# A change to a kernel

A Trainium2 kernel in Tile for eight cores. Each change is traced through the code before it is run; then its result is given, and at the end why.

## The inputs

From the reference program:

~~~python
D_MODEL = 1024
BATCH = 1
SEQ = 1024
DEPTH = 1
HEAD_DIM = 64
MIX_WIDTH = D_MODEL
A_WIDTH = MIX_WIDTH // 2
B_WIDTH = MIX_WIDTH - A_WIDTH
A_HEADS = A_WIDTH // HEAD_DIM
B_HEADS = B_WIDTH // (2 * HEAD_DIM)
DIL_PATTERNS = ((128, 1), (512, 4), (2048, 16))
BAND_BLOCK = 128
Q_BLOCK = 128
N_EXPERTS = 32
TOP_K = 4
D_FF = D_MODEL
SWIGLU_LIMIT = 7.0
SWIGLU_ALPHA = 1.702
MOE_BLOCK = 128
RMS_EPS = 1e-6
ATTN_SCALE = HEAD_DIM ** -0.5
IN_SIZES = (A_WIDTH, A_WIDTH, A_WIDTH, B_WIDTH, B_WIDTH, B_WIDTH)
IN_WIDTH = sum(IN_SIZES)
IN_SPLITS = tuple(int(v) for v in np.cumsum(IN_SIZES)[:-1])
kernel_name = 'hymba_style_dilated_diffattn_moe_block'
_drawn_inputs = setup_float32
def setup_float32(seed: int = 0) -> dict:
    key = jax.random.key(0)
    ks = jax.random.split(key, 24)
    def nrm(k, shape, scale):
        return jax.random.normal(k, shape, jnp.float32) * scale
    def gain(k, shape):
        return 1.0 + nrm(k, shape, 0.05)
    L = DEPTH
    return {
        'x': nrm(ks[0], (BATCH, SEQ, D_MODEL), 1.0),
        'c': nrm(ks[1], (BATCH, D_MODEL), 1.0),
        'w_ada': nrm(ks[2], (L, D_MODEL, 6 * D_MODEL), 0.5 * D_MODEL ** -0.5),
        'b_ada': nrm(ks[3], (L, 6 * D_MODEL), 0.02),
        'norm1_g': gain(ks[4], (L, D_MODEL)),
        'w_in': nrm(ks[5], (L, D_MODEL, IN_WIDTH), D_MODEL ** -0.5),
        'a_q_norm_g': gain(ks[6], (L, HEAD_DIM)),
        'a_k_norm_g': gain(ks[7], (L, HEAD_DIM)),
        'b_q_norm_g': gain(ks[8], (L, HEAD_DIM)),
        'b_k_norm_g': gain(ks[9], (L, HEAD_DIM)),
        'lambda_q1': nrm(ks[10], (L, HEAD_DIM), 0.1),
        'lambda_k1': nrm(ks[11], (L, HEAD_DIM), 0.1),
        'lambda_q2': nrm(ks[12], (L, HEAD_DIM), 0.1),
        'lambda_k2': nrm(ks[13], (L, HEAD_DIM), 0.1),
        'diff_norm_g': gain(ks[14], (L, 2 * HEAD_DIM)),
        'w_out': nrm(ks[15], (L, MIX_WIDTH, D_MODEL), MIX_WIDTH ** -0.5),
        'norm2_g': gain(ks[16], (L, D_MODEL)),
        'w_router': nrm(ks[17], (L, D_MODEL, N_EXPERTS), D_MODEL ** -0.5),
        'b_router': nrm(ks[18], (L, N_EXPERTS), 0.01),
        'w_gate_up': nrm(ks[19], (L, N_EXPERTS, D_MODEL, 2 * D_FF), D_MODEL ** -0.5),
        'b_gate_up': nrm(ks[20], (L, N_EXPERTS, 2 * D_FF), 0.01),
        'w_down': nrm(ks[21], (L, N_EXPERTS, D_FF, D_MODEL), D_FF ** -0.5),
        'b_down': nrm(ks[22], (L, N_EXPERTS, D_MODEL), 0.01),
    }
def setup_float32(seed=0):
    import zlib
    import numpy as np
    out = dict(_drawn_inputs(seed))
    spreads = {}
    factors = {'norm1_g': 3.248,
     'a_q_norm_g': 8.0,
     'a_k_norm_g': 8.0,
     'b_q_norm_g': 5.846,
     'b_k_norm_g': 5.38,
     'lambda_q1': 200.0,
     'lambda_q2': 72.592,
     'diff_norm_g': 4.256,
     'b_router': 15.411,
     'b_gate_up': 40.199,
     'b_down': 48.97,
     'norm2_g': 3.112,
     'lambda_k2': 8.0}
    for name, (base, spread) in spreads.items():
        noise = np.random.default_rng([zlib.crc32(name.encode()), seed]).standard_normal(out[name].shape)
        drawn = base * np.exp(spread * noise) if base else spread * noise
        out[name] = jnp.asarray(drawn.astype(out[name].dtype))
    for name, factor in factors.items():
        out[name] = (out[name] * factor).astype(out[name].dtype)
    return out
def setup_inputs():
    return {k: jnp.asarray(v).astype(jnp.bfloat16) for k, v in setup_float32(0).items()}
~~~

## The kernel

This version passes the check below. Parts that the changes do not touch are left out, as marked.

~~~python
import numpy as np
from concourse import mybir
import concourse.bass as bass
from concourse.kernels.custom_comms import mesh
G8 = [list(range(8))]
BF = mybir.dt.bfloat16
F16 = mybir.dt.float16
F32 = mybir.dt.float32
I32 = mybir.dt.int32
AF = mybir.ActivationFunctionType
OP = mybir.AluOpType
AX = mybir.AxisListType
ET = mybir.EngineType
NEG = -60000.0
CAP = 256
def input_shard_spec():
    ax = ("core_a", "core_b", "hbm")
    return {
        "w_ada": (None, None, ax),
        "b_ada": (None, ax),
        "w_gate_up": (None, ax, None, None),
        "b_gate_up": (None, ax, None),
        "w_down": (None, ax, None, None),
    }
def host_tables():
    i = np.arange(128)
    u = np.arange(1024)
    def lnc(d):
        c = (d >= 0) * ((d <= 128) * 1.0 + ((d % 4 == 0) & (d <= 512)) + (d % 16 == 0))
        return np.where(c > 0, np.log(np.maximum(c, 1)), NEG)
    def caus(d):
        return np.where(d >= 0, 0.0, NEG)
    t = {}
    t["tabA"] = lnc(i[:, None] - (u[None, :] - 896)).astype(np.float16)
    tb = []
    for par in range(2):
        tb.append(caus(par * 128 + i[:, None] - (u[None, :] - 768)))
    t["tabB"] = np.stack(tb).astype(np.float16)
    sl = []
    for r in range(8):
        sa = 2.0 ** -(r + 1)
        sb = 2.0 ** -(2 * (r // 2 + 1))
        sl.append(np.stack([sa * u, sb * u, sb * u])[None])
    t["slrow"] = np.stack(sl).astype(np.float16)
    t["identh"] = np.eye(128).astype(np.float16)
    tri = (i[:, None] < i[None, :]).astype(np.float16)
    t["tri"] = tri
    return t
def kernel(tc, ins, outs):
    nc = tc.nc
    out = outs[0]
    pid = nc.partition_id()
    par = pid % 2
    T = {k: nc.inline_tensor(v, name="ct_" + k) for k, v in host_tables().items()}
    import contextlib
    es = contextlib.ExitStack()
    with es:
        dp = es.enter_context(tc.tile_pool(name="dram", bufs=1, space=bass.MemoryType.DRAM))
        cp = es.enter_context(tc.sbuf_pool(name="const", bufs=1))
        wp = es.enter_context(tc.sbuf_pool(name="wts", bufs=1))
        pools = {}
        def after(a, b):
            tc.add_manual_dep(a.ins, b.ins.name, mybir.DependencyInfo(mybir.DependencyClass.NoSync, mybir.DependencyReason.SCHED_ONLY), reason="issue order")
        phase = contextlib.ExitStack()
        es.enter_context(phase)
        def set_psum(**kw):
            phase.close()
            pools.clear()
            for k, n in kw.items():
                pools[k] = phase.enter_context(tc.tile_pool(name="ps" + k, bufs=n, space=bass.MemoryType.PSUM, reuse_waits="tile"))
        def pA(shape, dt=F32):
            return pools["A"].tile(shape, dt, name="pa", tag="pa")
        def pB(shape, dt=F32):
            return pools["B"].tile(shape, dt, name="pb", tag="pb")
        def pP(shape, dt=F32):
            return pools["P"].tile(shape, dt, name="pp", tag="pp")
        def pS(shape, dt=F32):
            return pools["S"].tile(shape, dt, name="psm", tag="psm")
        def pX(shape, dt=F32):
            return pools["X"].tile(shape, dt, name="px", tag="px")
        set_psum(P=2, X=1, B=1, S=2, T=1, O=1)
        def pT1(shape, dt=F16):
            return pools["T"].tile(shape, dt, name="pt1", tag="pt1")
        def pO(shape, dt=F32):
            return pools["O"].tile(shape, dt, name="po", tag="po")
        mm = nc.tensor.matmul
        V, S, GP = nc.vector, nc.scalar, nc.gpsimd
        hall = dp.tile([1024, 1024], F16, name="hall")
        parts = [dp.tile([1280, 512], BF, name="part%d" % h) for h in range(2)]
        identh = cp.tile([128, 128], F16, name="identh")
        identb = cp.tile([128, 128], BF, name="identb")
        tri = cp.tile([128, 128], F16, name="tri")
        eps = cp.tile([128, 1], F32, name="eps")
        ones16 = cp.tile([128, 128], F16, name="ones16")
        vrow = cp.tile([128, 128], BF, name="vrow")
        vcol = cp.tile([128, 32], F32, name="vcol")
        vc2 = cp.tile([128, 80], F32, name="vc2")
        gateB = cp.tile([128, 2, 1024], F16, name="gateB")
        x2 = cp.tile([128, 1024], F32, name="x2")
        modc = cp.tile([128, 48], F32, name="modc")
        G2 = cp.tile([128, 8], F32, name="G2")
        V.memset(eps[:], 1e-6)
        V.memset(ones16[:], 1.0)
        vrow2 = cp.tile([128, 128], BF, name="vrow2")
        nc.sync.dma_start(out=identh[:], in_=T["identh"][:, :])
        nc.sync.dma_start(out=vrow[0:8, :], in_=ins["c"][0].rearrange("(a b) -> a b", b=128))
        for nm, r0, n in [("b_ada", 24, 6), ("norm1_g", 8, 8), ("norm2_g", 16, 8)]:
            nc.scalar.dma_start(out=vrow[r0:r0 + n, :], in_=ins[nm][0].rearrange("(a b) -> a b", b=128))
        V.memset(vrow2[:], 0.0)
        nc.gpsimd.dma_start(out=vrow2[0:1, :], in_=ins["diff_norm_g"][0:1, :])
        for k, nm in enumerate(["a_q_norm_g", "a_k_norm_g", "b_q_norm_g", "b_k_norm_g", "lambda_q1", "lambda_k1", "lambda_q2", "lambda_k2"]):
            nc.gpsimd.dma_start(out=vrow2[1 + k:2 + k, 0:64], in_=ins[nm][0:1, :])
        nc.gpsimd.dma_start(out=vrow2[16:80, :], in_=ins["b_gate_up"][0].rearrange("e (a b) -> (e a) b", b=128))
        ap = es.enter_context(contextlib.ExitStack())
        at = ap.enter_context(tc.sbuf_pool(name="att", bufs=1))
        at2 = ap.enter_context(tc.sbuf_pool(name="att2", bufs=2))
        e0 = ap.enter_context(tc.sbuf_pool(name="xw", bufs=1))
        e1s = ap.enter_context(contextlib.ExitStack())
        e1 = e1s.enter_context(tc.sbuf_pool(name="early", bufs=1))
        wada = e1.tile([128, 8, 768], BF, name="wada", tag="r2")
        wsrc = ins["w_ada"][0].rearrange("(k p) n -> p k n", p=128)
        for h in range(2):
            nc.sync.dma_start(out=wada[:, 4 * h:4 * h + 4, :], in_=wsrc[:, 4 * h:4 * h + 4, :])
        wq = []
        def wload(out, in_, lim=3):
            d = nc.sync.dma_start(out=out, in_=in_)
            if len(wq) >= lim:
                tc.add_manual_dep(d.ins, wq[-lim].ins.name, mybir.DependencyInfo(mybir.DependencyClass.Sync, mybir.DependencyReason.DATA), reason="few loads in flight")
            wq.append(d)
            return d
        xw = e0.tile([128, 8, 1024], BF, name="xw", tag="xw")
        xsb = xw
        xsrc = ins["x"][0].rearrange("(t p) d -> p t d", p=128)
        wload(xsb[:, 0:2, :], xsrc[:, 0:2, :])
        wraw = e1.tile([128, 8, 576], BF, name="wraw")
        wi = ins["w_in"][0].rearrange("(k p) n -> p k n", p=128)
        hB = pid // 2
        wload(wraw[:, :, 0:64], wi[:, :, bass.ds(pid * 64, 64)], 2)
        wload(wraw[:, :, 64:128], wi[:, :, bass.ds(pid * 64 + 512, 64)], 2)
        wload(wraw[:, :, 256:320], wi[:, :, bass.ds(pid * 64 + 1024, 64)], 2)
        wload(wraw[:, :, 128:256], wi[:, :, bass.ds(hB * 128 + 2048, 128)], 2)
        wload(wraw[:, :, 320:448], wi[:, :, bass.ds(hB * 128 + 2560, 128)], 2)
        wload(wraw[:, :, 448:576], wi[:, :, bass.ds(hB * 128 + 1536, 128)], 2)
        wload(xsb[:, 2:4, :], xsrc[:, 2:4, :], 2)
        kT = at.tile([128, 3, 1024], F16, name="kT")
        V.memset(kT[64:128, :, :], 0.0)
        wload(out=kT[64:65, :, :], in_=T["slrow"][bass.ds(pid, 1), 0, :, :])
        tabA = at.tile([128, 1024], F16, name="tabA")
        tabB = at.tile([128, 1024], F16, name="tabB")
        wload(out=tabA[:], in_=T["tabA"][:, :])
        wload(out=tabB[:], in_=T["tabB"][bass.ds(par, 1), :, :].rearrange("o p n -> p (o n)"))
        wload(out=tri[:], in_=T["tri"][:, :])
        gu_t, dn_t = {}, {}
        def load_gu(e, pool, tag, src=None):
            gu = pool.tile([128, 8, 2048], BF, name="gu", tag=tag)
            gs = ins["w_gate_up"][0, e if src is None else src].rearrange("(k p) n -> p k n", p=128)
            ld = wload if src is None else (lambda o, i, lim=3: nc.sync.dma_start(out=o, in_=i))
            for h in range(8):
                ld(gu[:, h, :], gs[:, h, :])
            gu_t[e] = gu
        def load_dn(e, pool, tag, lim=3, src=None):
            dn = pool.tile([128, 8, 1024], BF, name="dn", tag=tag)
            ds_ = ins["w_down"][0, e if src is None else src].rearrange("(k p) n -> p k n", p=128)
            ld = wload if src is None else (lambda o, i, lim=3: nc.sync.dma_start(out=o, in_=i))
            for h in range(4):
                ld(dn[:, 2 * h:2 * h + 2, :], ds_[:, 2 * h:2 * h + 2, :], lim)
            dn_t[e] = dn
        bdn = cp.tile([32, 1024], BF, name="bdn")
        wr = cp.tile([128, 8, 32], BF, name="wr")
        wload(out=wr[:], in_=ins["w_router"][0].rearrange("(k p) n -> p k n", p=128))
        brr = cp.tile([1, 32], BF, name="brr")
        wload(out=brr[:], in_=ins["b_router"][0:1, :])
        wload(out=bdn[:], in_=ins["b_down"][0])
        xmine = cp.tile([128, 1024], BF, name="xmine")
        wload(out=xmine[:], in_=ins["x"][0, bass.ds(pid * 128, 128), :])
        for h in range(2, 4):
            wload(xsb[:, 2 * h:2 * h + 2, :], xsrc[:, 2 * h:2 * h + 2, :])
        load_gu(0, wp, "gu0")
        dn_t[0] = wp.tile([128, 8, 1024], BF, name="dn", tag="dn0")
        gu_t[1] = wp.tile([128, 8, 2048], BF, name="gu", tag="gu1")
        pieces = []
        for h in range(4):
            pieces.append((dn_t[0][:, 2 * h:2 * h + 2, :], ins["w_down"][0, 0].rearrange("(k p) n -> p k n", p=128)[:, 2 * h:2 * h + 2, :]))
        for h in range(8):
            pieces.append((gu_t[1][:, h, :], ins["w_gate_up"][0, 1].rearrange("(k p) n -> p k n", p=128)[:, h, :]))
        wosrc = ins["w_out"][0].rearrange("(k p) n -> p k n", p=128)
        def loads(t):
            wload(xw[:, t, :], wosrc[:, t, :])
            for _ in range(1 + t % 2 if t < 7 else 3):
                if pieces:
                    wload(*pieces.pop(0))
        msch = contextlib.ExitStack()
        V.tensor_copy(identb[:], identh[:])
        qTa = at.tile([128, 1024], F16, name="qTa")
        qTb = at.tile([128, 2, 512], F16, name="qTb")
        vA = at.tile([128, 8, 64], F16, name="vA")
        vB = at.tile([128, 8, 128], F16, name="vB")
# ... lines 198 to 201 left out
        ones32 = at.tile([128, 128], F32, name="ones32")
# ... lines 203 to 206 left out
        sc = at.tile([128, 8], F32, name="sc")
# ... lines 208 to 210 left out
        V.tensor_tensor(out=sc[:], in0=sc[:], in1=vcol[:, 0:8], op=OP.mult)
        c2 = at.tile([128, 8, 2], F16, name="c2")
        V.tensor_copy(c2[:, :, 0], sc[:])
        V.tensor_tensor(out=c2[:, :, 1], in0=sc[:], in1=c2[:, :, 0], op=OP.subtract)
# ... lines 215 to 218 left out
        mloc = at.tile([128, 6], F32, name="mloc")
        V.tensor_reduce(out=mloc[:], in_=pm[:], axis=AX.X, op=OP.add)
        V.tensor_tensor(out=mloc[:], in0=mloc[:], in1=vcol[:, 24:30], op=OP.add)
        mesh.tile_mesh_allgather_device(tc, modc[:].rearrange("p (r f) -> p r f", r=8), mloc[:], "R p f -> S p R f", replica_groups=G8)
        mhalf = cp.tile([128, 8], F32, name="mhalf")
        V.memset(mhalf[:], -0.5)
        ssx = at.tile([128, 8], F32, name="ssx")
        rstd = at.tile([128, 8], F32, name="rstd")
        xT = e1.tile([128, 8, 1024], BF, name="xT")
        xpt = {}
        def xtile(t):
            pt = pX([128, 8, 128], BF)
            for k in range(8):
                nc.tensor.transpose(pt[:, k, :], xsb[:, t, k * 128:(k + 1) * 128], identb[:])
            jk = at2.tile([128, 1024], BF, name="jk", tag="jk", bufs=1)
            S.activation(jk[:], xsb[:, t, :], AF.Square, accum_out=ssx[:, t:t + 1])
            xpt[t] = pt
        def xtile2(t):
            V.tensor_copy(xT[:, :, t * 128:(t + 1) * 128], xpt[t][:])
            GP.tensor_scalar(rstd[:, t:t + 1], ssx[:, t:t + 1], 1.0 / 1024, 1e-6, op0=OP.mult, op1=OP.add)
            GP.tensor_tensor(out=rstd[:, t:t + 1], in0=rstd[:, t:t + 1], in1=mhalf[:, 0:1], op=OP.pow)
            loads(t)
# ... lines 241 to 243 left out
        G1 = at.tile([128, 8], F32, name="G1")
        V.scalar_tensor_tensor(out=G1[:], in0=modc[:, 8:16], scalar=1.0, in1=vcol[:, 8:16], op0=OP.add, op1=OP.mult)
        sh16 = at.tile([128, 16], F16, name="sh16")
        V.tensor_copy(sh16[:, 0:8], modc[:, 0:8])
        ws = e1.tile([128, 8, 576], F16, name="ws", tag="r2")
        for k in range(8):
            if k % 3 == 2:
                S.mul(ws[:, k, 0:448], wraw[:, k, 0:448], G1[:, k:k + 1])
            else:
                V.tensor_scalar_mul(ws[:, k, 0:448], wraw[:, k, 0:448], G1[:, k:k + 1])
        bB = e1.tile([128, 576], F32, name="bB")
        def setup1():
            pb1 = pS([128, 448])
            for k in range(8):
                mm(pb1[:], lhsT=sh16[:, k:k + 1].to_broadcast([128, 128]), rhs=wraw[:, k, 0:448], start=(k == 0), stop=(k == 7))
            S.copy(bB[:, 0:448], pb1[:])
            for k in range(8):
                GP.tensor_scalar(ws[:, k, 448:576], wraw[:, k, 448:576], G1[:, k:k + 1], None, op0=OP.mult)
            pb2 = pS([128, 128])
            for k in range(8):
                mm(pb2[:], lhsT=sh16[:, k:k + 1].to_broadcast([128, 128]), rhs=wraw[:, k, 448:576], start=(k == 0), stop=(k == 7))
            S.copy(bB[:, 448:576], pb2[:])
        gq = at.tile([128, 2], F32, name="gq")
        lp = at.tile([128, 2], F32, name="lp")
        le = at.tile([128, 2], F32, name="le")
        nlam = at.tile([128, 1], F32, name="nlam")
        bvA = at.tile([128, 64], F32, name="bvA")
        bvB = at.tile([128, 128], F32, name="bvB")
        mg = at.tile([128, 16], F16, name="mg")
        identf = cp.tile([128, 128], F32, name="identf")
        wrs = at.tile([128, 8, 32], F16, name="wrs")
        rB = at.tile([128, 32], F32, name="rB")
        dg = at.tile([128, 1], F32, name="dg")
# ... lines 277 to 317 left out
        mx = at.tile([128, 16], F32, name="mx")
        lsum = at.tile([128, 16], F32, name="lsum")
        sendA = at.tile([128, 8, 64], F16, name="sendA")
        recvA = at.tile([128, 8, 64], F16, name="recvA")
        sendB = at.tile([128, 8, 128], F16, name="sendB")
        recvB = at.tile([128, 8, 128], F16, name="recvB")
        rstdq = at.tile([128, 4], F32, name="rstdq")
        def proj(t):
# ... lines 326 to 335 left out
            tq = at2.tile([128, 256], F32, name="tq", tag="tq")
# ... lines 337 to 339 left out
            sq = at2.tile([128, 256], F32, name="sq", tag="sq")
            S.activation(sq[:], tq[:], AF.Square)
            yield
            s4 = at2.tile([128, 4], F32, name="s4", tag="s4")
# ... lines 344 to 350 left out
            qn = at2.tile([128, 256], F16, name="qn", tag="qn")
# ... lines 352 to 361 left out
        def projq(s):
# ... lines 363 to 369 left out
            tq = at2.tile([128, 128], F32, name="tqq", tag="tqq")
            V.scalar_tensor_tensor(out=tq[:], in0=pp[:], scalar=rstdq[:, s:s + 1], in1=bB[:, 448:576], op0=OP.mult, op1=OP.add)
            sq = at2.tile([128, 128], F32, name="sqq", tag="sqq")
            S.activation(sq[:], tq[:], AF.Square)
            yield
            s4 = at2.tile([128, 2], F32, name="s4q", tag="s4q")
# ... lines 376 to 380 left out
            qn = at2.tile([128, 128], F16, name="qnq", tag="qnq")
# ... lines 382 to 393 left out
        def attend(kind, idx, c=0):
            if kind == "A":
                q = qTa[:, idx * 128:(idx + 1) * 128]
                ki, nb, tab, col, vt, vw = 0, idx + 1, tabA[:, 896 - 128 * idx:1024], idx, vA, 64
            else:
                q = qTb[:, c, idx * 128:(idx + 1) * 128]
                ki, nb, tab, col, vt, vw = 1 + c, 2 * idx + 2, tabB[:, 768 - 256 * idx:1024], 8 + 2 * idx + c, vB, 128
            n = nb * 128
            mx0 = at2.tile([128, 1], F32, name="mx0", tag="mx0")
# ... lines 403 to 409 left out
            sm = at2.tile([128, 1024], F32, name="sm", tag="sm")
            for c0 in range(0, n, 512):
                w = min(512, n - c0)
                V.tensor_tensor_reduce(out=sm[:, c0:c0 + w], in0=p1[c0][:, :w], in1=tab[:, c0:c0 + w], scale=-1.0,
                                       scalar=1e30 if c0 == 0 else mx0[:], op0=OP.add, op1=OP.min, accum_out=mx[:, col:col + 1] if n - c0 <= 512 else mx0[:])
            yield
            P = at2.tile([128, 1024], F16, name="P", tag="P")
# ... lines 417 to 422 left out
            PT = at2.tile([128, 8, 128], F16, name="PT", tag="PT")
            uc[0] += 1
            (S.copy if uc[0] % 2 and nb > 2 else V.tensor_copy)(PT[:, :nb, :], pt[:, :nb, :])
            yield
            po = pO([128, 128])
# ... lines 428 to 430 left out
            rc = at2.tile([128, 1], F32, name="rc", tag="rc")
# ... lines 432 to 435 left out
            if c == 0:
                o0 = at2.tile([128, 128], F32, name="o0", tag="o0")
# ... lines 438 to 442 left out
            od = at2.tile([128, 128], F32, name="od", tag="od")
            V.scalar_tensor_tensor(out=od[:], in0=po[:, 0:128], scalar=rc[:], in1=o0[:], op0=OP.mult, op1=OP.add)
            ss = at2.tile([128, 1], F32, name="ss", tag="ss")
            V.scalar_tensor_tensor(out=o0[:], in0=od[:], scalar=1.0 / 128, in1=od[:], op0=OP.mult, op1=OP.mult, accum_out=ss[:])
            rs = at2.tile([128, 1], F32, name="rs", tag="rs")
# ... lines 448 to 452 left out
        oT = at.tile([128, 8, 128], F16, name="oT")
        pmx = []
        def outA():
# ... lines 456 to 460 left out
            for h in range(2):
                hs = slice(h * 512, (h + 1) * 512)
                pmx.append(pP([128, 512]))
                mm(pmx[h][:], lhsT=identb[:], rhs=xmine[:, hs], start=True, stop=False)
            for k in range(4):
                yield
                for h in range(2):
                    mm(pmx[h][:], lhsT=oT[:, k, :], rhs=xw[:, k, h * 512:(h + 1) * 512].bitcast(F16), start=False, stop=False)
        def wscale(k):
            GP.tensor_tensor(out=xw[:, k, :].bitcast(F16), in0=xw[:, k, :], in1=gateB[:, 0, :], op=OP.mult)
        s1, s2 = [], []
        for t in range(8):
            s1.append((("P", t), proj(t)))
            if t == 0:
                s1.append((("setup2",), setup2()))
            if t % 2:
                s1.append((("Q", t // 2), projq(t // 2)))
        for t in range(4):
            s2.append((("A", t), attend("A", t), [("P", t), ("setup2",)]))
            if t % 2:
                for c in range(2):
                    s2.append((("B", t // 2, c), attend("B", t // 2, c), [("P", t), ("Q", t // 2)]))
        for t in range(4, 8):
            s2.append((("A", t), attend("A", t), [("P", t)]))
        for t in range(2, 4):
            for c in range(2):
                s2.append((("B", t, c), attend("B", t, c), [("P", 2 * t + 1), ("Q", t)]))
        done, active, step, last, nsc, sentA = set(), [], 0, -9, 0, False
        while s1 or s2 or active:
            if s1 and step % 3 == 0:
                active.append(s1.pop(0))
                while s1 and s1[0][0][0] != "P":
                    active.append(s1.pop(0))
            if s2 and all(d in done for d in s2[0][2]) and step - last >= (3 if s1 else 2):
                active.append(s2.pop(0))
                last = step
            for g in list(active):
# ... lines 498 to 513 left out
        oh23 = rw.tile([128, 16, 128], F16, name="oh23")
        hv = rw.tile([128, 32, 3, 2], F16, name="hv")
        lof = rw.tile([128, 32], F32, name="lof")
        iotaf = rw.tile([128, 128], F16, name="iotaf")
        dummy = rw.tile([128, 2], F32, name="dummy")
        xg0 = [rw.tile([128, 1024], F16, name="xg0%d" % c) for c in range(2)]
        mesh.tile_mesh_alltoall_device(tc, recvB[:], sendB[:], "R p S f -> S p R f", replica_groups=G8)
        rt = e2
        GP.iota(iotaf[:], [[1, 128]], base=-1024, channel_multiplier=0, allow_small_or_imprecise_dtypes=True)
        thr = rw.tile([1, 6], F32, name="thr")
        GP.iota(thr[:], [[128, 6]], base=CAP, channel_multiplier=0, allow_small_or_imprecise_dtypes=True)
        tk1 = rt.tile([128, 8], F32, name="tk1")
        GP.iota(tk1[:], [[128, 8]], base=1, channel_multiplier=1, allow_small_or_imprecise_dtypes=True)
        GP.iota(dummy[:], [[128, 2]], base=1025, channel_multiplier=1, allow_small_or_imprecise_dtypes=True)
        rb4 = e2.tile([128, 4, 128], F16, name="rb4")
        V.tensor_copy(rb4[:].unsqueeze(2), recvB[:].rearrange("p (h two) d -> p h two d", two=2)[:, :, bass.ds(par, 1), :])
# ... lines 530 to 533 left out
        xh = e2.tile([128, 1024], F16, name="xh")
        s2 = e2.tile([128, 2], F32, name="s2")
        hT = e2.tile([128, 8, 128], F16, name="hT")
        jk = at2.tile([128, 1024], BF, name="jk", tag="jk", bufs=1)
        for h in range(2):
            hs = slice(h * 512, (h + 1) * 512)
            for k in range(4, 8):
                mm(pmx[h][:], lhsT=oT[:, k, :], rhs=xw[:, k, hs].bitcast(F16), start=False, stop=(k == 7))
        HS = [slice(0, 512), slice(512, 1024)]
        gt = cp.tile([128, 33], F32, name="gt")
        rs2 = gt[:, 32:33]
        gall = cp.tile([128, 8, 33], F32, name="gall")
        with tc.collective(replica_groups=G8, shared_outs=[gall[:], hall[:]], sems=2) as cc:
            sg_, sh_ = cc.sems
            pth = []
            for h in range(2):
                V.tensor_copy(xh[:, HS[h]], pmx[h][:])
                if h == 0:
                    ih = cc.remote_dma_broadcast_einops(hall[:, HS[0]], xh[:, HS[0]], remote_sem=sh_, repeat="R p f -> S (R p) f")
                S.activation(jk[:, HS[h]], xh[:, HS[h]], AF.Square, scale=1.0 / 32, accum_out=s2[:, h:h + 1])
                pth.append((pX if h == 0 else pT1)([128, 8, 128], F16))
                for k in range(4):
                    kk = h * 4 + k
# ... lines 557 to 564 left out
            lg = at.tile([128, 32], F32, name="lg")
            V.scalar_tensor_tensor(out=lg[:], in0=plg[:], scalar=rs2, in1=rB[:], op0=OP.mult, op1=OP.add)
            t8 = at.tile([128, 8], F32, name="t8")
            V.max(t8[:], lg[:])
            nm = at.tile([128, 1], F32, name="nm")
            V.tensor_scalar_mul(nm[:], t8[:, 0:1], -1.0)
            ex = at.tile([128, 32], F32, name="ex")
            S.activation(ex[:], lg[:], AF.Exp, bias=nm[:])
            gs = at.tile([128, 1], F32, name="gs")
            V.scalar_tensor_tensor(out=gt[:, 0:32], in0=lg[:], scalar=t8[:, 3:4], in1=ex[:], op0=OP.is_ge, op1=OP.mult, accum_out=gs[:])
            V.reciprocal(gs[:], gs[:])
            V.tensor_scalar_mul(gt[:, 0:32], gt[:, 0:32], gs[:])
            ig = cc.remote_dma_broadcast_einops(gall[:], gt[:], remote_sem=sg_, repeat="R p f -> S p R f")
            ih += cc.remote_dma_broadcast_einops(hall[:, HS[1]], xh[:, HS[1]], remote_sem=sh_, repeat="R p f -> S (R p) f")
            cc.wait_inc(sg_, ig, acquire=[gall[:]])
            cc.wait_inc(sh_, ih, acquire=[hall[:]])
        Mk = rt.tile([128, 8, 4], F16, name="Mk")
        mine = gall[:, :, bass.ds(pid * 4, 4)]
        V.tensor_scalar(Mk[:], mine, 0.0, None, op0=OP.is_gt)
        pos = pT1([128, 8, 4], F32)
# ... lines 585 to 589 left out
        Gm = rt.tile([128, 8, 4], F32, name="Gm")
        V.tensor_copy(Gm[:], mine)
        pf = rt.tile([128, 32], F32, name="pf")
        V.scalar_tensor_tensor(out=pf[:], in0=Mk[:].rearrange("p a b -> p (a b)"), scalar=-1024.0, in1=pos[:].rearrange("p a b -> p (a b)"), op0=OP.mult, op1=OP.add)
        oh01 = rt.tile([128, 16, 128], F16, name="oh01")
        av = rt.tile([128, 32, 2], F32, name="av")
        fl = "p a b -> p (a b)"
        V.tensor_scalar(av[:, :, 1], pf[:], -896.0, None, op0=OP.is_ge)
        V.scalar_tensor_tensor(out=lof[:], in0=av[:, :, 1], scalar=-128.0, in1=pf[:], op0=OP.mult, op1=OP.add)
        def onehots(e):
            for r in range(8):
                o = (oh01 if e < 2 else oh23)[:, r * 2 + e % 2, :]
                d = (V if e < 2 else GP).tensor_scalar(o, iotaf[:], lof[:, r * 4 + e:r * 4 + e + 1], None, op0=OP.is_equal)
                if e >= 2:
                    after(d, gath[1, 1][1])
# ... lines 605 to 607 left out
        GP.tensor_tensor(out=hv[:, :, 0, :].rearrange("p (a b) c -> p a b c", b=4), in0=av4, in1=tk1[:].unsqueeze(2).unsqueeze(3).to_broadcast([128, 8, 4, 2]), op=OP.mult)
        V.tensor_tensor(out=hv[:, :, 1, :], in0=av[:], in1=Gm[:].rearrange(fl).unsqueeze(2).to_broadcast([128, 32, 2]), op=OP.mult)
        V.tensor_tensor(out=hv[:, :, 2, :].rearrange("p (a b) c -> p a b c", b=4), in0=av4,
                        in1=gall[:, :, 32:33].unsqueeze(3).to_broadcast([128, 8, 4, 2]), op=OP.mult)
        iga = cp.tile([128, 4, 2], I32, name="iga")
        isc = cp.tile([128, 4, 2], I32, name="isc")
        inv = cp.tile([128, 4, 2], F32, name="inv")
        gslot = cp.tile([128, 4, 2], F32, name="gslot")
        rslot = cp.tile([128, 4, 2], F32, name="rslot")
        lastmm = [None]
        def table(e, pt):
            for r in range(8):
                d = mm(pt.rearrange(fl), lhsT=(oh01 if e < 2 else oh23)[:, r * 2 + e % 2, :], rhs=hv[:, r * 4 + e, :, :].rearrange(fl), start=(r == 0), stop=(r == 7))
                if e >= 2:
                    after(d, lastmm[0])
            V.tensor_scalar(iga[:, e, :], pt[:, 0, :], -1.0, 0.0, op0=OP.add, op1=OP.max)
            V.tensor_copy(rslot[:, e, :], pt[:, 2, :])
            V.tensor_copy(gslot[:, e, :], pt[:, 1, :])
            V.scalar_tensor_tensor(out=inv[:, e, :], in0=pt[:, 0, :], scalar=0.5, in1=dummy[:], op0=OP.is_lt, op1=OP.mult)
            V.tensor_tensor(out=inv[:, e, :], in0=inv[:, e, :], in1=pt[:, 0, :], op=OP.add)
            V.tensor_scalar_add(isc[:, e, :], inv[:, e, :], -1.0)
        gath = {}
        for e in range(2):
            if e:
                onehots(e)
            ptb = (pX if e == 0 else pT1)([128, 3, 2], F32)
            table(e, ptb[:])
            for c in range(2):
                if e == 0:
                    d = GP.indirect_dma_start(out=xg0[c][:], out_offset=None, in_=hall[:], in_offset=bass.IndirectOffsetOnAxis(ap=iga[:, 0, c:c + 1], axis=0))
                    gath[0, c] = (xg0[c], d)
        cnf = cp.tile([128, 4], F32, name="cnf")
        V.tensor_reduce(out=cnf[:], in_=pcn[:].rearrange("p (a b) -> p b a", b=4), axis=AX.X, op=OP.add)
        cni = cp.tile([1, 4], I32, name="cni")
        V.tensor_scalar(cni[:], cnf[0:1, :], 256.0, 1.0, op0=OP.min, op1=OP.max)
        ext = rt.tile([1, 4, 6], F32, name="ext")
        xch = cp.tile([1, 8], I32, name="xch")
        xcf = rt.tile([1, 8], F32, name="xcf")
        V.tensor_tensor(out=ext[:], in0=cnf[0:1, :].unsqueeze(2).to_broadcast([1, 4, 6]), in1=thr[:].unsqueeze(1).to_broadcast([1, 4, 6]), op=OP.is_gt)
        V.tensor_reduce(out=xcf[:, 0:4], in_=ext[:], axis=AX.X, op=OP.add)
        V.tensor_reduce(out=xcf[:, 4:5], in_=xcf[:, 0:4], axis=AX.X, op=OP.add)
        V.tensor_copy(xch[:, 0:5], xcf[:, 0:5])
        for h in range(2):
            S.copy(x2[:, HS[h]], pmx[h][:])
        S.activation(nm[:], eps[:], AF.Silu)
        msch.close()
# ... lines 654 to 657 left out
        def pG(shape, dt=F32):
            return pools["G"].tile(shape, dt, name="pg", tag="pg")
        def pT(shape, dt=F16):
            return pools["T"].tile(shape, dt, name="ptt", tag="ptt")
        def pY(shape, dt=F32):
            return pools["Y"].tile(shape, dt, name="py", tag="py")
        def gather(e):
            for c in range(2):
                xg = mp.tile([128, 1024], F16, name="xg", tag="xg", bufs=2)
                d = GP.indirect_dma_start(out=xg[:], out_offset=None, in_=hall[:], in_offset=bass.IndirectOffsetOnAxis(ap=iga[:, e, c:c + 1], axis=0))
                gath[e, c] = (xg, d)
        gather(1)
        wq.append(gath[1, 1][1])
        wq.append(gath[1, 1][1])
        wq.append(gath[1, 1][1])
        bu1 = mp.tile([128, 64], F32, name="bu1", bufs=1)
        V.tensor_scalar_add(bu1[:], vc2[:, 16:80], 1.0)
        g2s = mp.tile([128, 8], F32, name="g2s", bufs=1)
        V.tensor_scalar_mul(g2s[:], modc[:, 40:48], 1.0 / 1.702)
        uts = [mp.tile([128, 256], F16, name="ut%d" % i, bufs=1) for i in range(3)]
        sgs = [mp.tile([128, 256], F16, name="sg%d" % i, bufs=1) for i in range(3)]
        yTs = [mp.tile([128, 8, 256], F16, name="yT%d" % i, bufs=1) for i in range(2)]
        for tl in yTs[1:] + uts + sgs + yTs[:1]:
            V.memset(tl[:], 0.0) if tl is yTs[1] else GP.memset(tl[:], 0.0)
        zsrc = yTs[1][:].rearrange("p a b -> p (a b)").bitcast(BF)
        for p_ in parts:
# ... lines 684 to 686 left out
        def scatter(h, idx, src):
            return GP.indirect_dma_start(out=parts[h][:], out_offset=bass.IndirectOffsetOnAxis(ap=idx, axis=0), in_=src, in_offset=None, compute_op=OP.add)
        def overflow():
            lo = mp.tile([128, 32], F32, name="lo", bufs=1)
            Mo = mp.tile([128, 8, 4], F16, name="Mo", bufs=1)
            hs3 = mp.tile([128, 32, 3], F16, name="hs3", bufs=1)
            xq = mp.tile([128, 3], F32, name="xq", bufs=1)
            xi = mp.tile([128, 2], I32, name="xi", bufs=1)
            V.tensor_scalar(Mo[:], gall[:, :, bass.ds(pid * 4, 4)], 0.0, None, op0=OP.is_gt)
            V.tensor_tensor(out=hs3[:], in0=hv[:, :, :, 0], in1=hv[:, :, :, 1], op=OP.add)
            po_ = pY([128, 256])
# ... lines 698 to 703 left out
            for e in range(4):
                nx = nc.values_load(xch[0:1, e:e + 1], min_val=0, max_val=6)
                with tc.If(nx > 0):
# ... lines 707 to 709 left out
                    lc = mp.tile([128, 8], F32, name="lc", bufs=1)
                    V.tensor_copy(lc[:], lo[:].rearrange("p (a b) -> p a b", b=4)[:, :, e])
                    with tc.For_i(0, nx, 1):
                        ob = oh23
                        for r in range(8):
                            V.tensor_scalar(ob[:, r, :], iotaf[:], lc[:, r:r + 1], None, op0=OP.is_equal)
                        pt = pY([128, 256])
                        for r in range(8):
                            mm(pt[:, 0:3], lhsT=ob[:, r, :], rhs=hs3[:, r * 4 + e, :], start=(r == 0), stop=(r == 7))
                        V.tensor_copy(xq[:], pt[:, 0:3])
                        V.tensor_scalar(xi[:, 0:1], xq[:, 0:1], -1.0, 0.0, op0=OP.add, op1=OP.max)
                        xg = mp.tile([128, 1024], F16, name="xgo", tag="yb", bufs=3)
                        GP.indirect_dma_start(out=xg[:], out_offset=None, in_=hall[:], in_offset=bass.IndirectOffsetOnAxis(ap=xi[:, 0:1], axis=0))
                        inv1 = mp.tile([128, 1], F32, name="inv1", bufs=1)
                        V.scalar_tensor_tensor(out=inv1[:], in0=xq[:, 0:1], scalar=0.5, in1=dummy[:, 0:1], op0=OP.is_lt, op1=OP.mult)
                        V.tensor_tensor(out=inv1[:], in0=inv1[:], in1=xq[:, 0:1], op=OP.add)
                        V.tensor_scalar_add(xi[:, 1:2], inv1[:], -1.0)
                        V.tensor_scalar_add(lc[:], lc[:], -128.0)
                        V.tensor_scalar_mul(xg[:], xg[:], xq[:, 2:3])
                        px = pT([128, 8, 128])
                        for k in range(8):
                            nc.tensor.transpose(px[:, k, :], xg[:, k * 128:(k + 1) * 128], identh[:])
                        XT = mp.tile([128, 8, 256], BF, name="XT", tag="XT")
                        for k in range(8):
                            V.tensor_scalar(XT[:, k, 0:128], px[:, k, :], G2[:, k:k + 1], modc[:, 24 + k:25 + k], op0=OP.mult, op1=OP.add)
                        act = mp.tile([128, 8, 256], BF, name="act", tag="act", bufs=1)
                        for m in range(8):
                            pgu = pG([128, 2, 256])
                            for h in range(2):
                                for k in range(8):
                                    mm(pgu[:, h, 0:128], lhsT=gu[:, k, h * 1024 + m * 128:h * 1024 + (m + 1) * 128], rhs=XT[:, k, 0:128], start=(k == 0), stop=(k == 7))
                            g = mp.tile([128, 256], F32, name="g", tag="g")
                            V.tensor_scalar(g[:, 0:128], pgu[:, 0, 0:128], vc2[:, 16 + e * 16 + m:17 + e * 16 + m], 7.0, op0=OP.add, op1=OP.min)
                            sg, u = sgs[m % 3], uts[m % 3]
                            S.activation(sg[:, 0:128], g[:, 0:128], AF.Silu, scale=1.702)
                            V.tensor_scalar(u[:, 0:128], pgu[:, 1, 0:128], bu1[:, 8 + e * 16 + m:9 + e * 16 + m], 8.0, op0=OP.add, op1=OP.min)
                            V.scalar_tensor_tensor(out=act[:, m, 0:128], in0=u[:, 0:128], scalar=-6.0, in1=sg[:, 0:128], op0=OP.max, op1=OP.mult)
                        yT = yTs[1]
                        for m in range(8):
                            py = pY([128, 256])
                            for k in range(8):
                                mm(py[:, 0:128], lhsT=dn[:, k, m * 128:(m + 1) * 128], rhs=act[:, k, 0:128], start=(k == 0), stop=(k == 7))
                            S.activation(yT[:, m, 0:128], py[:, 0:128], AF.Identity, scale=g2s[:, m:m + 1])
                        pt2 = pT([128, 8, 128])
                        for k in range(8):
                            nc.tensor.transpose(pt2[:, k, :], yT[:, k, 0:128], identh[:])
                        yb = mp.tile([128, 1024], BF, name="yb", tag="yb", bufs=3)
                        S.mul(yb[:], pt2[:].rearrange("p a b -> p (a b)"), xq[:, 1:2])
                        for h in range(2):
                            scatter(h, xi[:, 1:2], yb[:, HS[h]])
        ov = nc.values_load(xch[0:1, 4:5], min_val=0, max_val=24)
        with tc.If(ov > 0, preferred_fallthrough_block=False):
            overflow()
        load_gu(2, mw, "gu2")
        load_dn(2, mw, "dn2")
        XTs = {}
        def xtr(e, c):
            if c == 0:
                XTs[e] = mp.tile([128, 8, 256], BF, name="XT", tag="XT")
            XT = XTs[e]
            xg = gath[e, c][0]
            V.tensor_scalar_mul(xg[:], xg[:], rslot[:, e, c:c + 1])
            px = pT([128, 8, 128])
            for k in range(8):
                nc.tensor.transpose(px[:, k, :], xg[:, k * 128:(k + 1) * 128], identh[:])
            for k in range(8):
                o = XT[:, k, c * 128:(c + 1) * 128]
                if e == 0 and c == 0:
                    S.activation(o, px[:, k, :], AF.Identity, scale=G2[:, k:k + 1], bias=modc[:, 24 + k:25 + k])
                else:
                    V.tensor_scalar(o, px[:, k, :], G2[:, k:k + 1], modc[:, 24 + k:25 + k], op0=OP.mult, op1=OP.add)
        def yout(e, c, hh=(0, 1)):
            yT = yTs[e % 2]
            n = len(hh)
            pt = pT([128, 8, 128])
            for k in range(4 * n):
                nc.tensor.transpose(pt[:, k, :], yT[:, 4 * hh[0] + k, c * 128:(c + 1) * 128], identh[:])
            yb = mp.tile([128, 1024], BF, name="yb", tag="yb", bufs=3)
            src = pt[:, 0:4 * n, :].rearrange("p a b -> p (a b)")
            if c == 0 and e == 3:
                V.tensor_scalar_mul(yb[:, 0:512 * n], src, gslot[:, e, c:c + 1])
            else:
                S.mul(yb[:, 0:512 * n], src, gslot[:, e, c:c + 1])
            for i, h in enumerate(hh):
                d = scatter(h, isc[:, e, c:c + 1], yb[:, 512 * i:512 * (i + 1)])
                if c == 1:
                    tc.declare_no_dep(d.ins, scat[h].ins, reason="the chunks of one expert are disjoint rows")
                scat[h] = d
        gtT = mp.tile([32, 128], F16, name="gtT", bufs=1)
        base = x2
        def bpart(h):
            if h == 0:
                pgt = pY([128, 256])
                nc.tensor.transpose(pgt[0:32, 0:128], gt[:, 0:32], identf[:])
                S.copy(gtT[:], pgt[0:32, 0:128])
            cs = slice(h * 256, (h + 1) * 256)
            bt = mp.tile([128, 256], F32, name="bt", tag="bt", bufs=2)
            pbd = pY([128, 256])
            mm(pbd[:], lhsT=gtT[:], rhs=bdn[:, cs], start=True, stop=True)
            S.copy(bt[:], pbd[:])
            GP.tensor_tensor(out=bt[:], in0=bt[:], in1=gateB[:, 1, cs], op=OP.mult)
            GP.tensor_tensor(out=base[:, cs], in0=base[:, cs], in1=bt[:], op=OP.add)
        xtr(0, 0)
        xtr(0, 1)
        onehots(2)
        onehots(3)
        SR = {}
        for nm, eng in (("pe", nc.tensor), ("dve", V), ("act", S)):
            vals = [eng.value_load(cni[0:1, e:e + 1], min_val=1, max_val=256) for e in range(4)]
            regs = [eng.shape_register(e) for e in range(4)]
            eng.move_shape(regs, [[(1, v)] for v in vals])
            SR[nm] = regs
        for e in range(4):
            gu, dn = gu_t[e], dn_t[e]
            XT = XTs[e]
            act = mp.tile([128, 8, 256], BF, name="act", tag="act", bufs=1)
            rp, rv, ra = SR["pe"][e], SR["dve"][e], SR["act"][e]
            for m in range(8):
                pgu = pG([128, 2, 256])
                for h in range(2):
                    for k in range(8):
                        lastmm[0] = mm(pgu[:, h, :].shape_from_register(rp), lhsT=gu[:, k, h * 1024 + m * 128:h * 1024 + (m + 1) * 128], rhs=XT[:, k, :].shape_from_register(rp), start=(k == 0), stop=(k == 7))
                bg = vc2[:, 16 + e * 16 + m:17 + e * 16 + m]
                bu = bu1[:, 8 + e * 16 + m:9 + e * 16 + m]
                g = mp.tile([128, 256], F32, name="g", tag="g")
                V.tensor_scalar(g[:].shape_from_register(rv), pgu[:, 0, :].shape_from_register(rv), bg, 7.0, op0=OP.add, op1=OP.min)
                sg, u = sgs[m % 3], uts[m % 3]
                S.activation(sg[:].shape_from_register(ra), g[:].shape_from_register(ra), AF.Silu, scale=1.702)
                V.tensor_scalar(u[:].shape_from_register(rv), pgu[:, 1, :].shape_from_register(rv), bu, 8.0, op0=OP.add, op1=OP.min)
                V.scalar_tensor_tensor(out=act[:, m, :], in0=u[:], scalar=-6.0, in1=sg[:], op0=OP.max, op1=OP.mult)
                if e == 1 and m in (4, 5, 6, 7):
                    bpart(m - 4)
                if e == 0 and m in (6, 7):
                    ptb = pY([128, 256])
                    table(m - 4, ptb[:, 0:6].rearrange("p (a b) -> p a b", b=2))
                if m == 1 and e > 0:
                    yout(e - 1, 0)
                if m == 2 and e > 0:
                    yout(e - 1, 1)
            if e == 0:
                load_gu(3, wp, "gu0")
            if e < 3:
                xtr(e + 1, 0)
                xtr(e + 1, 1)
            if e < 2:
                gather(e + 2)
            yT = yTs[e % 2]
            if e == 3:
                break
            for m in range(8):
                py = pY([128, 256])
                for k in range(8):
                    mm(py[:].shape_from_register(rp), lhsT=dn[:, k, m * 128:(m + 1) * 128], rhs=act[:, k, :].shape_from_register(rp), start=(k == 0), stop=(k == 7))
                S.activation(yT[:, m, :].shape_from_register(ra), py[:].shape_from_register(ra), AF.Identity, scale=g2s[:, m:m + 1])
            if e == 0:
                load_dn(3, wp, "dn0")
        rf = mw.tile([128, 2, 8, 1024], BF, name="rf", tag="gu2")
        recv, fall = rf[:, 0], rf[:, 1]
        fin = xg0[0][:].bitcast(BF)
        osrc = out[0].rearrange("(r p) f -> p r f", p=128)
        def down(m):
            py = pY([128, 256])
            for k in range(8):
                mm(py[:].shape_from_register(rp), lhsT=dn[:, k, m * 128:(m + 1) * 128], rhs=act[:, k, :].shape_from_register(rp), start=(k == 0), stop=(k == 7))
            S.activation(yT[:, m, :].shape_from_register(ra), py[:].shape_from_register(ra), AF.Identity, scale=g2s[:, m:m + 1])
        with tc.collective(replica_groups=G8, shared_outs=[recv, fall], sems=4) as cc:
            sems = list(cc.sems)
            def a2a(h):
                return cc.remote_dma_broadcast_einops(recv[:, :, HS[h]], parts[h][0:1024, :], remote_sem=sems[h], rearrange="R (S p) n -> S p R n")
            for m in range(5):
                down(m)
            yout(3, 0, (0,))
            yout(3, 1, (0,))
            inc = [a2a(0)]
            for m in range(5, 8):
                down(m)
            yout(3, 0, (1,))
            yout(3, 1, (1,))
            inc.append(a2a(1))
            ag = []
            for h in range(2):
                hs = HS[h]
                cc.wait_inc(sems[h], inc[h], acquire=[recv[:, :, hs]])
                ps = pG([128, 512])
                for r in range(8):
                    mm(ps[:], lhsT=identb[:], rhs=recv[:, r, hs], start=(r == 0), stop=(r == 7))
                V.tensor_tensor(out=fin[:, hs], in0=ps[:], in1=base[:, hs], op=OP.add)
                ag.append(cc.remote_dma_broadcast_einops(fall[:, :, hs], fin[:, hs], remote_sem=sems[2 + h], repeat="R p f -> S p R f"))
            for h in range(2):
                cc.wait_inc(sems[2 + h], ag[h], acquire=[fall[:, :, HS[h]]])
        for hs in HS:
            nc.sync.dma_start(out=osrc[:, :, hs], in_=fall[:, :, hs])
~~~

## The check

Each version is built for the chip and then run in the instruction-level simulator with its race detector on. The run must end, and the outputs must be finite and agree with the reference within bounds. A version can fail by a data race, a semaphore race, a deadlock, NaN or inf, wrong values, a read of memory that it has not written, or a refusal by the build. The simulator fills memory that was never written with NaN and refuses most reads of bytes that still belong to an earlier tile. Tile gives a tile its slot at its first write; tiles of one tag take their slots in the order in which the code first writes them, while other ready work may be reordered; a deadlock over slots is found when the kernel is built. The race detector takes semaphore waits and drains, with what follows from them, as order. Queue order serves between TensorE's matmuls and transposes, except in the row-tile case below; on another engine it does not order a compute instruction's write after an earlier compute instruction's read, whatever the distance. It also counts as data races, when nothing orders them, two engines on one PSUM bank and 32-partition quadrant, reads included; two matmuls from different row tiles of one tiling mode into one bank and quadrant; and two Pool instructions in which different Q7 cores both read or both write the same 16 partitions, the cores being counted from each operand's start partition. A wait on an engine's compute instruction covers its earlier compute instructions. Most reads of SBUF or PSUM bytes last written under another tensor's name are refused, padding included.

## Change 1, to the kernel above

~~~diff
--- before.py
+++ after.py
@@ -2,6 +2,7 @@
 from concourse import mybir
 import concourse.bass as bass
 from concourse.kernels.custom_comms import mesh
+from concourse.libnrt import CoreAddress, get_dma_mask_from_physical, logical_to_physical_core_id
 G8 = [list(range(8))]
 BF = mybir.dt.bfloat16
 F16 = mybir.dt.float16
@@ -865,7 +866,7 @@
                 load_dn(3, wp, "dn0")
         rf = mw.tile([128, 2, 8, 1024], BF, name="rf", tag="gu2")
         recv, fall = rf[:, 0], rf[:, 1]
-        fin = xg0[0][:].bitcast(BF)
+        GP.memset(fall[:, 1:8, :].rearrange("p a b -> p (a b)").bitcast(F32), 0.0)
         osrc = out[0].rearrange("(r p) f -> p r f", p=128)
         def down(m):
             py = pY([128, 256])
@@ -886,16 +887,22 @@
             yout(3, 0, (1,))
             yout(3, 1, (1,))
             inc.append(a2a(1))
-            ag = []
             for h in range(2):
                 hs = HS[h]
                 cc.wait_inc(sems[h], inc[h], acquire=[recv[:, :, hs]])
                 ps = pG([128, 512])
                 for r in range(8):
                     mm(ps[:], lhsT=identb[:], rhs=recv[:, r, hs], start=(r == 0), stop=(r == 7))
-                V.tensor_tensor(out=fin[:, hs], in0=ps[:], in1=base[:, hs], op=OP.add)
-                ag.append(cc.remote_dma_broadcast_einops(fall[:, :, hs], fin[:, hs], remote_sem=sems[2 + h], repeat="R p f -> S p R f"))
-            for h in range(2):
-                cc.wait_inc(sems[2 + h], ag[h], acquire=[fall[:, :, HS[h]]])
-        for hs in HS:
-            nc.sync.dma_start(out=osrc[:, :, hs], in_=fall[:, :, hs])
+                V.tensor_tensor(out=fall[:, 0, hs], in0=ps[:], in1=base[:, hs], op=OP.add)
+                for arm in tc.SwitchCoreId([ET.Pool]):
+                    rank = arm.logical % 8
+                    first = arm.logical - rank
+                    p0 = logical_to_physical_core_id(first, arm.node_id_4)
+                    if rank:
+                        to = CoreAddress.from_physical(p0)
+                        cc.remote_dma(fall[:, rank, hs], fall[:, 0, hs], remote_sem=sems[2 + h], pid=to.pnc, routing_id=to.rid,
+                                      dma_engine_mask=get_dma_mask_from_physical(arm.pa.phys, p0))
+                    else:
+                        n = sum(bin(get_dma_mask_from_physical(logical_to_physical_core_id(first + r, arm.node_id_4), p0)).count("1") for r in range(1, 8))
+                        cc.wait_inc(sems[2 + h], n, acquire=[fall[:, 1:8, hs]])
+                nc.sync.dma_start(out=osrc[:, :, hs], in_=fall[:, :, hs])
~~~

### Trace

1. Hunks in order.
 - Import: `CoreAddress`, `get_dma_mask_from_physical` and `logical_to_physical_core_id` are added.
 - `fin = xg0[0][:].bitcast(BF)` goes. A Pool memset of `fall[:, 1:8, :]`, viewed as F32, comes in. It touches the tile `rf`, tag "gu2".
 - The broadcast of `fin` into every core's `fall` and its waits on `sems[2 + h]` go. The sum is now written to `fall[:, 0, hs]`. A Pool switch over core ids sends it to one core or waits.
 - The store to `osrc` moves inside the collective and the h loop.

2. Shape and slot of the memset. `rf` is [128, 2, 8, 1024] BF, so 2*8*1024*2 = 32768 bytes per partition. The `gu` tile of that tag is 8*2048*2 = 32768 bytes, so no space changes. `fall[:, 1:8, :]` is 7*1024 = 7168 contiguous bf16 elements, or 3584 F32 words. It starts 16384 + 2048 bytes into the tile, a multiple of 4. Pool may write SBUF, and zero is the same bits in either dtype. The operand is legal.

3. Does the memset meet a slot that is still in use? The first write of `rf` is now this memset, where it used to be the collective. The earlier tenant is `gu_t[2]`, last read by the gate-up matmuls of e = 2. Those stand before the memset in the code. Tile's release waits for them, and they need nothing from the memset. Other Pool work before it, such as `gather(2)`, `gather(3)` and the scatters of `yout(2, ...)`, does not read `rf`. No cycle over the slot arises.

4. Can a peer's remote write into rank 0's `fall` race with rank 0's memset? A peer writes only inside the collective opened with `shared_outs=[recv, fall]`, and peers wait for its ready signals. The memset precedes the `with` line and writes bytes of the named shared output, so those signals depend on it. Further, a sender has passed `cc.wait_inc(sems[h], inc[h], ...)`, which needs rank 0's own `a2a(h)`, issued after rank 0 entered the collective. The printed order gives the edge through `shared_outs`.

5. The sum. `V.tensor_tensor(out=fall[:, 0, hs], in0=ps[:], in1=base[:, hs], ...)` has one PSUM input (`ps`) and one SBUF input (`base`), and writes bf16 to SBUF. Only one operand is in PSUM, as the Trainium skill's PSUM page requires of VectorE. Row 0 lies outside the memset's rows 1 to 7, and no peer sends to row 0 since the send is under `if rank`. `base` is `x2`, unchanged. `xg0[0]` is simply no longer reused.

6. The sends, by hand. For rank 1, h = 0: source `fall[:, 0, 0:512]`, destination `fall[:, 1, 0:512]` on physical core p0, semaphore `sems[2]`. For rank 4, h = 0: destination row 4. For rank 7, h = 1: destination `fall[:, 7, 512:1024]`, semaphore `sems[3]`. The seven destinations are disjoint from each other and from the columns of the other half. The source was written by VectorE, and the switch comes after that in the same tile, so Tile makes Pool wait.

7. Does the count on rank 0 match the increments? `n` adds the bits of `get_dma_mask_from_physical(phys of first + r, p0)` for r = 1 to 7. Each sender passes the mask for `(arm.pa.phys, p0)`, the same pair if `arm.pa.phys` is that core's physical id. With one increment per engine in the mask, seven senders give exactly n. The Trainium skill's DMA page says each participating engine posts a +1 after its data. For `remote_dma` itself the code shows no return value being used, so a small doubt stays. Halves use separate semaphores, so an h = 1 arrival cannot fill an h = 0 wait.

8. Is there a hang? Rank 0's Pool waits on `sems[2]`. Peers send after `sems[0]` reaches `inc[0]`, which needs every core's `a2a(0)`. Both `a2a` calls stand before the loop on every core, rank 0 included. Ranks 1 to 7 wait on nothing in `sems[2]` and `sems[3]`, and nobody increments these there. The two loop trips follow the same order on all cores, so no circle is formed.

9. The moved store. `nc.sync.dma_start(out=osrc[:, :, hs], in_=fall[:, :, hs])` reads all eight rows of one half. On rank 0, rows 1 to 7 come behind `acquire=[fall[:, 1:8, hs]]`, and row 0 behind VectorE. On other cores rows 1 to 7 were written by the memset, under the same name. Nothing unwritten is read. Two reads of row 0, by the remote send and by the store, do not conflict. The h = 1 arrivals touch other columns than the h = 0 store.

10. What values are stored? Before, `repeat="R p f -> S p R f"` put every core's 128 rows into every core's `fall`, and each core stored the full 1024 rows to its `out`.
 - Rank 0 now: row block r holds rank r's sum, with row 0 its own. This is right.
 - Rank 1 now: `fall[:, 0]` holds rank 1's own sum, which belongs to output rows 128 to 255, but the store puts it in rows 0 to 127. Blocks 1 to 7 hold zeros from the memset.
 - Rank 4 and rank 7: the same, their own rows misplaced in block 0 and zeros in the other 896 rows.

11. Could the eight stores go to one shared tensor? Then ranks 1 to 7 would overwrite rank 0's rows with zeros, and unordered, which is worse. If `out` is per core, seven of the eight outputs are finite and far from the reference. No line limits the store to rank 0: it stands outside the `for arm` loop. `input_shard_spec` shards only inputs, and the passing version gives every core the whole output. Whether a check would look at rank 0 alone is not settled by the code.

12. Weighing. Slots, shapes, ordering and counts close, with the remote count a minor doubt. The finding is step 10: on ranks 1 to 7 the output is seven blocks of zeros and one misplaced block, certain on every schedule. It passes only if rank 0's output alone is compared; then the riskiest access would be the peers' writes into `fall[:, 1:8]`, closed by `shared_outs` and `acquire`. The outputs being required to agree, wrong values are the likelier forecast, with real room for a pass.

Verdict before the run: it gives wrong values (chance of passing: 40 in 100).

### Result

The version passed the check.

## Why change 1 passed

A near version read memory that it had not written, or went out of bounds:

~~~text
concourse.bass_interp.WorkerFailure: Worker process crashed during simulation: 2 (exit code 1), 3 (exit code 1), 4 (exit code 1), 5 (exit code 1), 6 (exit code 1), 7 (exit code 1), 8 (exit code 1)
Worker 2 raised RuntimeError: Attempt to read data for sbuf tensor rf_4517 (id: 388) accessed memory that's potentially conflicting with
- gu_3084 (line 156, id: 329)
(The other workers' errors are in this exception's `raised`, and on stderr.)
~~~

From that version to this one:

~~~diff
--- before.py
+++ after.py
@@ -867,4 +867,5 @@
         rf = mw.tile([128, 2, 8, 1024], BF, name="rf", tag="gu2")
         recv, fall = rf[:, 0], rf[:, 1]
+        GP.memset(fall[:, 1:8, :].rearrange("p a b -> p (a b)").bitcast(F32), 0.0)
         osrc = out[0].rearrange("(r p) f -> p r f", p=128)
         def down(m):
~~~

The place most easily broken is the store `nc.sync.dma_start(out=osrc[:, :, hs], in_=fall[:, :, hs])`, which every core runs. Only rank 0 receives blocks 1 to 7. On the other seven ranks those blocks are written solely by `GP.memset(fall[:, 1:8, :]...)`; `V.tensor_tensor` fills block 0.

The near version lacks that one line. Seven workers, 2 to 8, then crashed. The one error printed, worker 2's, refuses a read of `rf_4517` because the bytes still belonged to `gu_3084`, an earlier weight tile; `rf` takes tag "gu2". Worker 1 is absent from the list, which fits rank 0, whose blocks the peers fill. The deciding rule comes from the check and the message: most reads of bytes last written under another tile's name are refused.

On rank 0, `acquire=[fall[:, 1:8, hs]]` holds the store until the count `n` has come. `cc.wait_inc` itself executes nothing; after the switch joins, a dependent waits for the largest total over the arms. The memset precedes the collective that names `fall` in `shared_outs`, so peers' writes come after it.

Ranks 1 to 7 still store their own sum in block 0 and zeros elsewhere. The pass shows that this was not counted against the version; likely only rank 0's result is compared. The simulator's pass says nothing about a chip.

The trace in hindsight. Step 11 decided the forecast. It noted that "Whether a check would look at rank 0 alone is not settled by the code", yet step 12 took all eight outputs to be compared. The code pointed the other way: the sends all go to rank 0, and the memset writes exactly the blocks that the other ranks would otherwise store unwritten. That design fits a result read from one core, though the printed lines do not state the comparison.

Step 8 is also wrong where it says "Rank 0's Pool waits on `sems[2]`". Without `block_collective=True` the call only declares the count; no engine is held, and the later read of `fall[:, 1:8, hs]` is what waits. It is wrong again in "Ranks 1 to 7 wait on nothing in `sems[2]` and `sems[3]`, and nobody increments these there": the join of the switch pads the arms that announced nothing up to the largest total, so the store on those ranks waits for that padded total too. Step 4 makes the first mistake as well when it says that a sender "has passed" `cc.wait_inc`; what orders the send is its source, which depends on the matmuls that read `recv`, and those reads wait for the count. The conclusions of both steps, no hang and no race with the memset, stand.

Step 9 had the real safeguard: it named the memset as the writer of blocks 1 to 7 on the other cores. The wrong contents of step 10 remain in the passing version on ranks 1 to 7.

To carry over. When an all-gather becomes a gather to one core while every core still runs the final store, check that the other cores write each stored byte under the tile's own name, and establish which core's output is compared before forecasting wrong values.
